# Transformer layer with two attention kinds, Strassen-style feed-forward and norms

A Trainium2 kernel in Tile, and a series of changes to it. Each change is traced through the code, then its result is given.

The kernel runs one transformer layer on a [1024, 1024] activation: two kinds of attention heads, an output projection, a gated feed-forward with a short convolution, and RMS norms. The projection and feed-forward products are made from float32r high and low parts by the three matmuls of `mm3`; ScalarE mostly writes the high part, and GpSimd or VectorE subtracts it from the source to give the low part. The feed-forward uses a Strassen-like scheme of seven products per step: `produce` fills `wspl` pair tiles from raw weights in `wraw` and sums in `sp_`, running ahead of the matmuls along `stream`. Products land in one-bank PSUM tiles of `ps_u` and `ps_p`, and in the down projection `tt` adds them into, or subtracts them from, the sixteen `y[m, c]` tiles. Dependencies between tile accesses and the slots of each tag order the engines, while the SP queue, which carries most DMAs, is kept in code order by `tc.manual_schedule`.

## The inputs

The reference program's inputs, by name, type and shape:

~~~text
x: float32 [1, 1024, 1024]
attn_norm_g: float32 [1, 1024]
w_in: float32 [1, 1024, 3080]
forget_bias: float32 [1, 8]
fox_out_g: float32 [1, 512]
sb_out_g: float32 [1, 512]
w_out: float32 [1, 1024, 1024]
ffn_norm_g: float32 [1, 1024]
w_up: float32 [1, 1024, 5632]
conv_w: float32 [1, 3, 5632]
conv_b: float32 [1, 5632]
w_down: float32 [1, 2816, 1024]
final_norm_g: float32 [1024]
~~~

## The kernel

This version passes the check below. Parts that the changes do not touch are left out, as marked.

~~~python
from contextlib import ExitStack
from functools import partial
import concourse.bass as bass
import concourse.tile as tile
from concourse import mybir
from concourse.masks import make_identity
from concourse._compat import with_exitstack
F32 = mybir.dt.float32
F32R = mybir.dt.float32r
BF16 = mybir.dt.bfloat16
AF = mybir.ActivationFunctionType
ALU = mybir.AluOpType
PSUM = bass.MemoryType.PSUM
DRAM = bass.MemoryType.DRAM
P = 128
D = 1024
T = 1024
KT = D // P
TB = T // P
NPAIR = 8
NFOX = 4
DFF = 2816
NJ = DFF // P
NPRE = 3
KN = (4, 3, 3)
NCH = len(KN)
PLAIN = 2 * sum(KN)
EPS = 1e-6
NEG = -1.0e30
SCALE = 0.125
CHUNKS = {
# ... lines 32 to 40 left out
C_GA, C_GO, C_GF, C_GL, C_CB, C_CW = 0, 8, 16, 24, 32, 32 + 2 * NJ
NCOL = 32 + 8 * NJ
PORD = ("a11", "s2", "a22", "a12", "s1", "s3", "s4")
PORD_D = ("a11", "a22", "s1", "s2", "a12", "s4", "s3")
ONTO = {"s2": "a11", "s4": "s1", "s3": "a11"}
LO_UP = ("s3", "s1")
LO_FIRST = ("a11", "a22", "a12")
ORDER, ORDER_LAST = (0, 1, 3, 2), (0, 1, 3, 2)
LAG, LEAD, RATE, PAUSE, TRC = 3, 40.0, 1.327, 12.0, 0.67
UA = 3
PARTS = ((0, 512), (512, 256), (768, 256))
NORM_AT = ((1, 3), (2, 3), (3, 0))
ROWS_AT = ((1, 6), (2, 6), (3, 1))
FINISH_AT = ((3, 0), (3, 1), (3, 3))
POOL_ROWS = (1, 3, 5, 7)
def f32(ap):
    return ap.bitcast(F32)
@with_exitstack
def layer(ctx, tc, xT, wqk, wv0, wv, wout, wup, wdn, cols, fbias, yT):
    nc = tc.nc
    act = nc.scalar.activation
    ctx.enter_context(tc.manual_schedule(engines={mybir.EngineType.SP}))
    const = ctx.enter_context(tc.tile_pool(name="const", bufs=1))
    dram = ctx.enter_context(tc.tile_pool(name="dram", bufs=1, space=DRAM))
    wraw = ctx.enter_context(tc.tile_pool(name="wraw", bufs=2, side="right"))
    wspl = ctx.enter_context(tc.tile_pool(name="wspl", bufs=3, side="right"))
    ident = const.tile([P, P], F32, name="ident")
    identb = const.tile([P, P], BF16, name="identb")
    ones = const.tile([P, 1], F32, name="ones")
    mask_f = const.tile([P, P], BF16, name="mask_f")
    mask_s = const.tile([P, P], BF16, name="mask_s")
    def constants():
        make_identity(nc, ident)
        nc.vector.tensor_copy(identb, ident)
        nc.vector.memset(ones, 1.0)
        maskw = stg.tile([P, P], F32, name="maskw", tag="full")
        nc.gpsimd.memset(maskw, 0.0)
        nc.gpsimd.affine_select(maskw, maskw, pattern=[[-1, P]], compare_op=ALU.is_ge,
                                fill=NEG, base=0, channel_multiplier=1)
        nc.vector.tensor_copy(mask_f, maskw)
        nc.gpsimd.affine_select(maskw, maskw, pattern=[[-1, P]], compare_op=ALU.is_ge,
                                fill=NEG, base=-1, channel_multiplier=1)
        nc.vector.tensor_copy(mask_s, maskw)
    warm = const.tile([P, 1], F32, name="warm")
    nc.vector.memset(warm, 0.0)
    act(warm, warm, AF.Square)
    col = const.tile([P, NCOL], F32, name="col")
    nc.scalar.dma_start(col, cols)
    fb = const.tile([P, 8], F32, name="fb")
    nc.scalar.dma_start(fb, fbias.to_broadcast([P, 8]))
    rst = const.tile([P, TB], F32, name="rst")
    rg = [const.tile([P, TB], F32, name=f"rg{g}") for g in range(2)]
    ss = [const.tile([P, TB], F32, name=f"ss{g}") for g in range(2)]
    def gcol(base, k):
        return col[:, base + k:base + k + 1]
    wq = []
    class W:
        def __init__(self, src, n, pieces=4, act=False):
            self.act = act
            self.src, self.n, self.pieces, self.done = src, n, pieces, 0
            self.raw = self.hi = self.lo = None
            self.pool, self.tag, self.own = wspl, "w", False
            self.index = len(wq)
            wq.append(self)
        def dma(self, a=0, b=None):
            if self.raw is None:
                self.raw = wraw.tile([P, 1056], F32, name="wraw")
            elif a == 0:
                return
            b = b or self.n
            nc.sync.dma_start(self.raw[:, a:b], self.src[:, a:b])
        def split(self, upto):
            if self.done == 0 and upto > 0:
                self.dma()
                self.hi = self.pool.tile([P, self.n if self.own else 1056], F32R, name=self.tag + "h")
                self.lo = self.pool.tile([P, self.n if self.own else 1056], F32R, name=self.tag + "l")
            while self.done < upto:
                q = self.n // self.pieces
                sl = slice(self.done * q, (self.done + 1) * q)
                if self.act:
                    nc.scalar.copy(self.hi[:, sl], self.raw[:, sl])
                else:
                    nc.gpsimd.tensor_scalar(self.hi[:, sl], self.raw[:, sl], 1.0, 0.0, ALU.mult, ALU.add)
                nc.gpsimd.tensor_tensor(self.lo[:, sl], self.raw[:, sl], f32(self.hi[:, sl]), ALU.subtract)
                self.done += 1
        def get(self):
            self.split(self.pieces)
            return self.hi, self.lo
        def ahead(self, frac):
            for d in (1, 2):
                if self.index + d < len(wq):
                    n = wq[self.index + d]
                    n.dma()
                    if d == 1:
                        n.split(min(n.pieces, int(frac * n.pieces + 0.01)))
    def mm3(ps, ah, al, bh, bl, start, stop, more=False):
        nc.tensor.matmul(ps, ah, bh, start=start, stop=False, skip_group_check=more)
        nc.tensor.matmul(ps, ah, bl, start=False, stop=False, skip_group_check=more)
        nc.tensor.matmul(ps, al, bh, start=False, stop=stop, skip_group_check=more)
    small = ctx.enter_context(tc.tile_pool(name="small", bufs=4))
    def rsqrt_mean(out, ssum, n, width):
        v = small.tile([P, TB], F32, name="rs_v")[:, :n]
        s = small.tile([P, TB], F32, name="rs_s")[:, :n]
        nc.vector.tensor_scalar(v, ssum, 1.0 / width, EPS, ALU.mult, ALU.add)
        act(s, v, AF.Sqrt)
        nc.vector.reciprocal(s, s)
        t = small.tile([P, TB], F32, name="rs_t")[:, :n]
        nc.vector.tensor_tensor(t, s, s, ALU.mult)
        nc.vector.tensor_tensor(t, t, v, ALU.mult)
        nc.vector.tensor_scalar(t, t, -0.5, 1.5, ALU.mult, ALU.add)
        nc.vector.tensor_tensor(out, s, t, ALU.mult)
    def col_sums(ps, sq, ntb):
        for tb in range(ntb):
            nc.tensor.matmul(ps[:, tb:tb + 1], sq[:, tb * P:(tb + 1) * P], ones,
                             start=True, stop=True)
    def spread(ps, r, tb0, n):
        for j in range(n):
            nc.tensor.transpose(ps[:, j * P:(j + 1) * P],
                                r[:, tb0 + j:tb0 + j + 1].to_broadcast([P, P]), ident)
    def flat(ap):
        return ap.rearrange("p k c -> p (k c)")
    w_qk, w_v, w_o, w_up = {}, {}, {}, {}
    for p in range(NPAIR):
        if p and p % 2 == 0:
            for kh in range(2):
                w_v[p + kh] = W(flat(wv[p // 2 - 1, kh]), 1024)
# ... lines 167 to 178 left out
    ps_p = ctx.enter_context(tc.tile_pool(name="ps_p", bufs=2, space=PSUM))
    qkd = [dram.tile([2, P, T], F32, name=f"qkd{u}") for u in range(2 * NPAIR)]
    vd = [dram.tile([2, T, 2, P], F32, name=f"vd{j}") for j in range(NPAIR // 2)]
    od = [dram.tile([P, T], F32, name=f"od{p}") for p in range(NPAIR)]
    nfd = dram.tile([8, T], F32, name="nfd")
    x2d = [[dram.tile([P, 512], F32, name=f"x2d{m}_{c}") for c in range(2)] for m in range(KT)]
    x2f = [[dram.tile([P, 512], F32, name=f"x2f{m}_{c}") for c in range(2)] for m in range(KT)]
    td = [[dram.tile([P, 512], F32, name=f"td{p}_{i}") for i in range(7)] for p in range(NJ // 2)]
    xpool = ExitStack()
    xgp = xpool.enter_context(tc.tile_pool(name="xgp", bufs=1, side="right"))
    xh = [xgp.tile([P, T], F32R, name=f"xh{k}") for k in range(KT)]
    xl = [xgp.tile([P, T], F32R, name=f"xl{k}") for k in range(KT)]
    attn = ExitStack()
    stg = ctx.enter_context(tc.tile_pool(name="stg", bufs=2))
    rbc = const.tile([P, T], F32, name="rbc")
    qks = ExitStack()
    vsp = qks.enter_context(tc.tile_pool(name="vsp", bufs=3))
    def evac_qk(u, c, ps, pool=None):
        pool = pool or stg
        full = pool.tile([P, 512], F32, name="full")
        nc.vector.scalar_tensor_tensor(full, ps, SCALE if u % 2 == 0 else 1.0,
                                       rbc[:, c * 512:(c + 1) * 512], op0=ALU.mult, op1=ALU.mult)
        hl = pool.tile([P, 2, 512], F32R, name="hl")
        nc.scalar.copy(hl[:, 0, :], full)
        eng = nc.gpsimd if pool is stg else nc.vector
        eng.tensor_tensor(hl[:, 1, :], full, f32(hl[:, 0, :]), ALU.subtract)
        nc.sync.dma_start(qkd[u][:, :, c * 512:(c + 1) * 512].rearrange("h p t -> p h t"), f32(hl))
    def wslice(t, k, n=P):
        return t[:, k * n:(k + 1) * n]
    def qk_unit(u):
        w = w_qk[u]
        box = {}
        def step(c, k):
            if k == 0:
                box[c] = ps_p.tile([P, 512], F32, name="pj")
            wh, wl = w.get()
            sl = slice(c * 512, (c + 1) * 512)
            mm3(box[c], wslice(wh, k), wslice(wl, k), xh[k][:, sl], xl[k][:, sl],
                k == 0, k == KT - 1)
            w.ahead((c * KT + k + 1) / (2 * KT))
            if k == KT - 1:
                evac_qk(u, c, box[c])
# ... lines 221 to 223 left out
    yf = const.tile([P, TB, 8], F32, name="yf")
    def v_quarter(j):
        n = 264 if j == 0 else 256
        box = {}
        def step(tb, k0):
            if k0 == 0:
                box[tb] = ps_p.tile([P, 512], F32, name="pj")
# ... lines 231 to 243 left out
            vs = vsp.tile([P, 2, 4, 64], F32R, name="vs")
# ... lines 245 to 258 left out
    def forget_gate():
        def t(name):
            return small.tile([P, TB * 8], F32, name=name, bufs=1)
# ... lines 262 to 274 left out
    def forget_scan(pool, nm):
        l = fgt["l"]
        nf = stg.tile([8, T], F32, name="nf", tag="hl")
        for c2 in range(2):
            ps = pool.tile([P, 512], F32, name=nm)
# ... lines 280 to 282 left out
            lt = stg.tile([8, 512], F32, name="lt", tag="full")
# ... lines 284 to 287 left out
    with tc.tile_pool(name="ps_0", bufs=6, space=PSUM) as ps0, \
            tc.tile_pool(name="st0", bufs=4) as st0:
        sqa = st0.tile([P, T], F32, name="sqa", bufs=1)
        psq = {}
        xr = []
        for k in range(KT):
            xr.append(st0.tile([P, T], F32, name=f"xr{k}", bufs=1))
# ... lines 295 to 303 left out
        for k in range(KT):
# ... lines 305 to 312 left out
            else:
                sq = st0.tile([P, T], F32, name="sq", bufs=2)
# ... lines 315 to 319 left out
        for k in range(KT):
            if k == KT - 1:
                pss = ps0.tile([P, 512], F32, name="p0")
                col_sums(pss, sqa, TB)
                rsqrt_mean(rst, pss[:, :TB], TB, D)
            for u in range(2):
                wh, wl = w_qk[u].get()
                for c in range(2):
                    if k == 0:
                        psq[u, c] = ps0.tile([P, 512], F32, name="p0")
# ... lines 330 to 334 left out
        for c in range(2):
            pb = ps0.tile([P, 512], F32, name="p0")
# ... lines 337 to 341 left out
    fp = qks.enter_context(tc.tile_pool(name="fp", bufs=2))
    qkp = qks.enter_context(tc.tile_pool(name="qkp", bufs=2))
    vp = qks.enter_context(tc.tile_pool(name="vp", bufs=2))
    bcp = attn.enter_context(tc.tile_pool(name="bcp", bufs=1))
    ptp = attn.enter_context(tc.tile_pool(name="ptp", bufs=2))
    pp = attn.enter_context(tc.tile_pool(name="pp", bufs=4))
    op = attn.enter_context(tc.tile_pool(name="op", bufs=1))
    ps_s = attn.enter_context(tc.tile_pool(name="ps_s", bufs=3, space=PSUM))
    ps_t = attn.enter_context(tc.tile_pool(name="ps_t", bufs=2, space=PSUM))
    ps_o = attn.enter_context(tc.tile_pool(name="ps_o", bufs=1, space=PSUM))
    NQ = 2
    oacc = bcp.tile([P, T], F32, name="oacc")
    qi = []
    ptl = [[bcp.tile([P, 512], F32R, name=f"pt{n}{i}") for n in "hl"] for i in range(2)]
# ... lines 356 to 362 left out
    def defer(n, f):
        pend.append([n, f])
    def tick():
        run = []
        for e in pend:
            e[0] -= 1
            if e[0] < 0:
                run.append(e)
        for e in run:
            pend.remove(e)
            e[1]()
    def load_head(p, hb):
        while fill["ready"] < p:
            step_fill()
        h0 = hb * 64
        q = qkp.tile([P, T], F32R, name="q")
        kh = qkp.tile([P, T], F32R, name="kh")
        kl = qkp.tile([P, T], F32R, name="kl")
        nc.sync.dma_start(f32(q), qkd[2 * p][:, h0:h0 + 64, :])
        for s, t in enumerate((kh, kl)):
            for r in (0, 64):
                nc.sync.dma_start(f32(t[r:r + 64]), qkd[2 * p + 1][s, h0:h0 + 64, :])
        heads[p, hb] = [q, kh, kl, None, None]
    def load_v(p, hb):
        vt = vp.tile([P, TB, P], F32R, name="vt")
        nc.sync.dma_start(f32(vt), vd[p // 2][p % 2, :, hb, :].rearrange("(b t) c -> t b c", t=P))
        heads[p, hb][3] = vt
        if p < NFOX:
            fbt = fp.tile([P, T + 1], F32, name="fbt")[:, :T]
            hd = 2 * p + hb
            nc.sync.dma_start(fbt, nfd[hd:hd + 1, :].to_broadcast([P, T]))
            heads[p, hb][4] = fbt
        if hb == 0:
            heads["o", p] = op.tile([P, T], F32, name="ot")
    def score(p, hb, i, ws):
# ... lines 398 to 400 left out
        w = pp.tile([P, T], F32, name="w")
        ws[i] = w
        m = None
        if not fox:
            if len(qi) < NQ:
                qi.append(fp.tile([P, T + 1], F32, name="fbt"))
# ... lines 407 to 409 left out
        for c0, cn in CHUNKS[i]:
            s = ps_s.tile([P, 512], F32, name="s")
# ... lines 412 to 420 left out
            if fox:
                m2 = small.tile([P, 1], F32, name="m")
# ... lines 423 to 429 left out
        if fox:
            l = small.tile([P, 1], F32, name="l")
            act(w[:, :n], w[:, :n], AF.Exp, scale=-1.0, bias=m, accum_out=l)
            def rest():
                nc.vector.reciprocal(l, l)
                nc.gpsimd.tensor_scalar(w[:, :n], w[:, :n], l, 1.0, ALU.mult, ALU.mult)
        else:
            def rest():
                rev = slice(T - 1, T - n - 1 if n < T else None, -1)
                nc.vector.tensor_tensor_scan(qt[:, rev], qt[:, rev], qt[:, rev], 1.0, ALU.mult, ALU.bypass)
                nc.gpsimd.tensor_tensor(w[:, :n], w[:, :n], qt[:, T - n + 1:T + 1], ALU.mult)
        defer(0, rest)
    def trans(g, mm, ws, box):
        last = mm == g
        z = P if last else 0
        tp = ps_t.tile([P, 512], F32, name="tp")
# ... lines 446 to 454 left out
        else:
            ph = ptp.tile([P, 512], F32R, name="ph")
            pl = ptp.tile([P, 512], F32R, name="pl")
# ... lines 458 to 460 left out
    def pv(p, hb, g, mm, box):
        vt = heads[p, hb][3]
        if mm == 0:
            box["o"] = ps_o.tile([P, 256], F32, name="o")
# ... lines 465 to 470 left out
        if mm == g:
# ... lines 472 to 474 left out
            def fold():
                tm = op.tile([P, 256], F32, name="tm")
                nc.vector.tensor_copy(tm[r], o[r2])
                nc.vector.tensor_tensor(ot[r, g * 256:(g + 1) * 256], o[r], tm[r], ALU.add)
            defer(0, fold)
    def finish(p):
        ot = heads["o", p]
        g = 0 if p < NFOX else 1
        def go():
# ... lines 484 to 490 left out
            sq = pp.tile([P, T], F32, name="osq", tag="w")
# ... lines 492 to 499 left out
        def sums(sq, pool, nm):
            pss = pool.tile([P, 512], F32, name=nm)
            col_sums(pss, sq, TB)
            rsqrt_mean(rg[g], pss[:, :TB], TB, D // 2)
# ... lines 504 to 536 left out
    def group_spread(g, dst, pool, nm):
        for c in range(2):
            pb = pool.tile([P, 512], F32, name=nm)
            spread(pb, rg[g], 4 * c, 4)
            nc.scalar.copy(dst[:, c * 512:(c + 1) * 512], pb)
    def load_og(p, last=False):
        if p == NPAIR - 1:
            raw = heads["o", p]
        else:
            raw = stg.tile([P, T], F32, name="oraw", tag="hl")
            nc.sync.dma_start(raw, od[p])
        pool = fill["ogp"] if p < NFOX else fill["ogs"]
        hi = pool.tile([P, T], F32R, name=f"ogh{p}")
        lo = pool.tile([P, T], F32R, name=f"ogl{p}")
        act(hi, raw, AF.Copy, scale=gcol(C_GO, p))
        nc.vector.scalar_tensor_tensor(lo, raw, gcol(C_GO, p), f32(hi), op0=ALU.mult, op1=ALU.subtract)
        fill["og"][p] = (hi, lo)
    def open_out():
        xpool.close()
        fill["ogs"] = osx.enter_context(tc.tile_pool(name="ogs", bufs=1, side="right"))
        fill["ogp"] = ogf.enter_context(tc.tile_pool(name="ogp", bufs=1, side="right"))
        group_spread(0, rbc, ps_p, "pj")
        fill["og"] = {}
        for p in range(4):
            load_og(p)
    def out_step(part, m, c, k, ps):
        og = fill["og"]
        sl = slice(c * 512, (c + 1) * 512)
        w = w_o[part, m // 2]
        wh, wl = w.get()
        kk = (m % 2) * 4 + k
        oh, ol = og[k if part == 0 else 4 + k]
        mm3(ps, wslice(wh, kk), wslice(wl, kk), oh[:, sl], ol[:, sl], k == 0, k == 3)
        return w, sl
    def fox_out():
        box = {}
        def step(m, c, k):
            if c == 0 and k == 0:
                box["x"] = stg.tile([P, T], F32, name="xin", tag="hl")
                nc.sync.dma_start(box["x"], xT[m * P:(m + 1) * P, :])
            if k == 0:
                box["p"] = ps_p.tile([P, 512], F32, name="pj")
            w, sl = out_step(0, m, c, k, box["p"])
            w.ahead(((m % 2) * 8 + c * 4 + k + 1) / 16)
            if k == 3:
                t = stg.tile([P, 512], F32, name="t1", tag="full")
# ... lines 583 to 589 left out
    def fill_stream():
# ... lines 591 to 600 left out
        yield 0, open_out
        yield PAUSE, lambda: None
        yield from fox_out()
    fs = fill_stream()
    tf = ta = 0.0
    def step_fill():
        nonlocal tf
        nxt = next(fs, None)
        if nxt is None:
            return False
        tf += nxt[0]
        nxt[1]()
        return True
    def fill_to(t):
        while tf < t and step_fill():
            pass
    fill_to(10.0)
# ... lines 618 to 627 left out
    for m in range(2):
        box[m] = ps_p.tile([P, 512], F32, name="pj")
# ... lines 630 to 639 left out
    ogf.close()
    x2x = ExitStack()
    b1p = ctx.enter_context(tc.tile_pool(name="b1p", bufs=1))
    sp_ = ctx.enter_context(tc.tile_pool(name="sp_", bufs=1))
    x2p = x2x.enter_context(tc.tile_pool(name="x2p", bufs=1))
    ps_u = ctx.enter_context(tc.tile_pool(name="ps_u", bufs=6, space=PSUM))
    def halves(pool, name):
        return [[pool.tile([P, 512], F32R, name=f"{name}{n}{k}") for n in "hl"] for k in range(4)]
    b11, b21 = halves(b1p, "b11"), halves(b1p, "b21")
    x2 = {}
    def load_x2(m, c):
        x2[m, c] = x2p.tile([P, 512], F32, name=f"x2_{m}_{c}")
        nc.sync.dma_start(x2[m, c], x2d[m][c])
# ... lines 653 to 655 left out
    def bank():
        turn[0] += 1
        if (turn[0] - 1) % 8 < 6:
            return ps_u.tile([P, 512], F32, name="u")
        return ps_p.tile([P, 512], F32, name="pj")
    def norm_cols(sqs, n):
        pn = bank()
        for tb in range(n):
            for i, sq in enumerate(sqs):
                nc.tensor.matmul(pn[:, tb:tb + 1], sq[:, tb * P:(tb + 1) * P], ones,
                                 start=(i == 0), stop=(i == len(sqs) - 1))
        rr = small.tile([P, TB], F32, name="rr")
        rsqrt_mean(rr[:, :n], pn[:, :n], n, D)
        return rr
    def norm_rows(rr, n, dst):
        pb = bank()
        spread(pb, rr, 0, n)
        nc.scalar.copy(dst, pb[:, :n * P])
    def split(dst, src, eng=None):
        nc.scalar.copy(dst[0], src)
        (eng or nc.vector).tensor_tensor(dst[1], src, f32(dst[0]), ALU.subtract)
    def normed(k, c):
        t = x2[k, c]
        nc.vector.scalar_tensor_tensor(t, t, gcol(C_GF, k), rbc[:, c * 512:(c + 1) * 512],
                                       op0=ALU.mult, op1=ALU.mult)
        return t
    sqs = {}
    for c in range(2):
        sl = slice(c * 512, (c + 1) * 512)
        for m in range(KT):
            if (m, c) not in x2:
                load_x2(m, c)
            if c == 0:
                if m + 4 < KT and (m + 4, 0) not in x2:
                    load_x2(m + 4, 0)
                if m >= 4:
                    for q in (2 * m - 8, 2 * m - 7):
                        load_x2(q, 1)
            if c == 0 and m < 2:
                ps = box[m]
            else:
                ps = bank()
                for k in range(4):
                    w, _ = out_step(1 + c, m, c, k, ps)
                    w.ahead(((m % 2) * 4 + k + 1) / 8)
            t = stg.tile([P, 512], F32, name="t1", tag="full")
# ... lines 702 to 704 left out
            if m == 0:
                if c == 1:
                    rr = norm_cols(sqs[0], 4)
                sqa = x2p.tile([P, 512], F32, name="sqa")
                act(sqa, x2[m, c], AF.Square)
            else:
                sq = stg.tile([P, 512], F32, name="sq", tag="hl")
                act(sq, x2[m, c], AF.Square)
                if m < KT - 1:
                    nc.gpsimd.tensor_tensor(sqa, sqa, sq, ALU.add)
                else:
                    sqs[c] = (sqa, sq)
            if c == 1:
                if m == 1:
                    norm_rows(rr, 4, rbc[:, :512])
                elif m > 1:
                    for k in (m - 2,) if m < 6 else (2 * m - 8, 2 * m - 7):
                        f = normed(k, 0)
                        split(b11[k] if k < 4 else b21[k - 4], f)
    osx.close()
    tp_ = ctx.enter_context(tc.tile_pool(name="tblk", bufs=1, side="right"))
    t2, t4, t1, t3, b22 = (halves(tp_, n) for n in ("t2", "t4", "t1", "t3", "b22"))
    def product(w, o, b, n=4, onto=None):
        ps = onto or bank()
        wh, wl = w
        for k in range(n):
            sl = slice(o + k * P, o + (k + 1) * P)
            mm3(ps, wh[:, sl], wl[:, sl], b[k][0], b[k][1], k == 0 and onto is None, k == n - 1,
                onto is not None)
        return ps
    steps = [("u", j, 4) for j in range(NJ)] + [(c, mp, KN[c]) for c in range(NCH) for mp in range(KT // 2)]
    NS = len(steps)
    st = [dict() for _ in steps]
    def first(j):
        w = w_up[j]
        st[j]["m1"] = product(w.get(), 0, b11)
        w.ahead(0.5)
    def second(j):
        w = w_up[j]
        st[j]["m2"] = product(w.get(), 512, b21)
        w.ahead(1.0)
    first(0)
    rr = norm_cols(sqs[1], 4)
    for q in (3, 7):
        act(x2[q, 1], x2[q, 1], AF.Copy, scale=gcol(C_GF, q))
    norm_rows(rr, 4, rbc[:, 512:])
    first(1)
    first(2)
    stream = [(j, n) for j in range(NS) for n in (PORD if j < NJ else PORD_D)
              if j >= NPRE or n not in ("a11", "a12")]
    made, tiles, plain = {}, {}, {}
    pos = [0]
    def weights(j, half):
        c, i, kn = steps[j]
        if c == "u":
            return flat(wup[2 * i + half])
        o = (sum(KN[:c]) * KT + (2 * i + half) * kn) * 2 * P * P
        return wdn[o:o + 2 * kn * P * P].rearrange("(p c) -> p c", p=P)
    def raws(j):
        if j < NS and "g" not in st[j]:
            for n, half in (("v", 1), ("g", 0)):
                t = wraw.tile([P, 1056], F32, name="wraw")[:, :2 * P * steps[j][2]]
                st[j][n] = t
                nc.sync.dma_start(t, weights(j, half))
        if j == NS:
            for q in range(2):
                plain[q] = wraw.tile([P, 1056], F32, name="wraw")
                o = (PLAIN * KT + 8 * q) * P * P
                nc.sync.dma_start(plain[q][:, :1024],
                                  wdn[o:o + 8 * P * P].rearrange("(p c) -> p c", p=P))
    def sums(j):
        d = st[j]
        w = steps[j][2] * P
        g, v = d["g"], d["v"]
        for n in ("s1", "s2", "s3"):
            d[n] = sp_.tile([P, 512], F32, name=n)[:, :w]
        d["s4"] = d["s2"]
        nc.gpsimd.tensor_tensor(d["s1"], v[:, :w], v[:, w:], ALU.add)
        nc.gpsimd.tensor_tensor(d["s2"], d["s1"], g[:, :w], ALU.subtract)
    def sums2(j):
        d = st[j]
        w = steps[j][2] * P
        g, v = d["g"], d["v"]
        nc.gpsimd.tensor_tensor(d["s3"], g[:, :w], v[:, :w], ALU.subtract)
        nc.gpsimd.tensor_tensor(d["s4"], g[:, w:], d["s2"], ALU.subtract)
    def pair_tile():
        return wspl.tile([P, 1056], F32R, name="wh"), wspl.tile([P, 1056], F32R, name="wl")
    def produce(i):
        j, n = stream[i]
        if i % 2 == 0:
            tiles[i // 2] = pair_tile()
        h, l = tiles[i // 2]
        w = steps[j][2] * P
        o = (i % 2) * 512
        raws(j)
        d = st[j]
        if n[0] == "s" and "s1" not in d:
            sums(j)
        src = {"a11": lambda: d["g"][:, :w], "a12": lambda: d["g"][:, w:],
               "a22": lambda: d["v"][:, w:]}.get(n, lambda: d[n])()
        nc.scalar.copy(h[:, o:o + w], src)
        eng = nc.vector if j > NJ or n in (LO_UP if j < NJ else LO_FIRST) else nc.gpsimd
        eng.tensor_tensor(l[:, o:o + w], src, f32(h[:, o:o + w]), ALU.subtract)
        made[j, n] = ((h, l), o)
        if n == "s2":
            sums2(j)
        if n == ("a12" if j >= NPRE else "a22"):
            raws(j + 1)
    def plain_split(q):
        h, l = pair_tile()
        for o in (0, 512):
            sl = slice(o, o + 512)
            nc.scalar.copy(h[:, sl], plain[q][:, sl])
            (nc.vector if o else nc.gpsimd).tensor_tensor(l[:, sl], plain[q][:, sl], f32(h[:, sl]), ALU.subtract)
        plain[q] = (h, l)
    def ahead_to(i):
        while pos[0] < min(i + 1, len(stream)):
            produce(pos[0])
            pos[0] += 1
# ... lines 824 to 827 left out
    for j in range(2):
        hold[j] = stg.tile([P, T], F32, name="hold", tag="hl")
        nc.scalar.copy(hold[j][:, :512], st[j]["m1"])
    def hi(dst, src):
        nc.scalar.copy(dst[0], src)
    def lo(dst, src):
        nc.vector.tensor_tensor(dst[1], src, f32(dst[0]), ALU.subtract)
    def c11(j):
        nc.vector.tensor_tensor(hold[j][:, 512:], st[j]["m2"], hold[j][:, :512], ALU.add)
    x4 = {}
    for k in range(4):
        f12, f22, f11, f21 = x2[k, 1], x2[k + 4, 1], x2[k, 0], x2[k + 4, 0]
        for q in (k, k + 4):
            if q in (3, 7):
                nc.gpsimd.tensor_tensor(x2[q, 1], x2[q, 1], rbc[:, 512:], ALU.mult)
            else:
                normed(q, 1)
        nc.vector.tensor_tensor(f11, f12, f11, ALU.subtract)
        if k:
            lo(t2[k - 1], x4[k - 1])
        if k == 2:
            x4[k] = x2p.tile([P, 512], F32, name="sqa")
        else:
            x4[k] = stg.tile([P, 512], F32, name="t2f", tag="full")
        nc.vector.tensor_tensor(x4[k], f22, f11, ALU.subtract)
        hi(t2[k], x4[k])
        nc.vector.tensor_tensor(f21, x4[k], f21, ALU.subtract)
# ... lines 855 to 880 left out
    upp = up.enter_context(tc.tile_pool(name="upp", bufs=1))
    for j in range(NPRE):
        m1[j] = upp.tile([P, 512], F32, name="m1s", bufs=UA)
        ua[j] = upp.tile([P, T], F32, name="ua", bufs=UA)
# ... lines 885 to 890 left out
    def conv(t, u, us):
        cw = C_CW + 3 * u
        act(t, us, AF.Identity, scale=col[:, cw + 2:cw + 3], bias=gcol(C_CB, u))
        for s, tap in ((1, 1), (2, 0)):
            nc.vector.scalar_tensor_tensor(t[:, s:], us[:, :T - s], col[:, cw + tap:cw + tap + 1],
                                           t[:, s:], op0=ALU.mult, op1=ALU.add)
# ... lines 897 to 901 left out
    def stage(upphase):
        i = buf["n"] % 6
        buf["n"] += 1
        if upphase:
            if i in (0, 1):
                if i == 0:
                    buf["ua"] = upp.tile([P, T], F32, name="ua", bufs=UA)
                return buf["ua"][:, i * 512:(i + 1) * 512]
            if i in (3, 5):
                return upp.tile([P, 512], F32, name="m1s", bufs=UA)
        elif i % 3:
            if i % 3 == 1:
                buf["hl"] = stg.tile([P, T], F32, name="hl", tag="hl")
            return buf["hl"][:, (i % 3 - 1) * 512:(i % 3) * 512]
        return stg.tile([P, 512], F32, name="ffr", tag="full")
    def operand(dst, src, upphase, eng=None):
        raw = stage(upphase)
        nc.sync.dma_start(raw, src)
        split(dst, raw, eng)
    def operands(n, c, upphase):
        for i in range(KN[c]):
            operand(bmat[n][i], td[sum(KN[:c]) + i][kind[n]], upphase,
                    nc.gpsimd if i == 0 else None)
    def save(p, n, t):
        nc.sync.dma_start(td[p][kind[n]], t)
    def combine(p, fe, fo):
# ... lines 928 to 931 left out
        x1 = stg.tile([P, 512], F32, name="x1", tag="full")
        tt(x1, b12_, b11_, ALU.subtract)
        save(p, "s1", x1)
        x2_ = stg.tile([P, 512], F32, name="x2", tag="full")
# ... lines 936 to 939 left out
        x4 = stg.tile([P, 512], F32, name="x4", tag="full")
# ... lines 941 to 943 left out
    for j in range(NJ):
        d = st[j]
        for n in PORD:
# ... lines 947 to 952 left out
            if n == "a11":
                m1[j] = upp.tile([P, 512], F32, name="m1s", bufs=UA)
                nc.scalar.copy(m1[j], ps)
            elif n == "s2":
                u2 = upp.tile([P, 512], F32, name="u2")
# ... lines 958 to 960 left out
            elif n == "s1":
                u4 = upp.tile([P, 512], F32, name="u4")
                tt(u4, ps, u2, ALU.add)
                m5 = ps
            elif n == "s3":
                u3 = upp.tile([P, 512], F32, name="u3")
                ub = upp.tile([P, T], F32, name="ub")
                tt(u3, ps, u2, ALU.add)
                tt(ub[:, 512:], m5, u3, ALU.add)
                tt(ub[:, :512], u3, m4, ALU.subtract)
            elif n == "a12":
                ua[j] = upp.tile([P, T], F32, name="ua", bufs=UA)
                tt(ua[j][:, :512], ps, m1[j], ALU.add)
            elif n == "s4":
                tt(ua[j][:, 512:], ps, u4, ALU.add)
            if j == NJ - 1:
                operands(n, 0, True)
        tv = upp.tile([P, T], F32, name="tv")
        conv(tv, 2 * j + 1, ub)
        tg = stg.tile([P, T], F32, name="tg", tag="hl")
        conv(tg, 2 * j, ua[j])
        act(tg, tg, AF.Silu)
        tt(tg, tg, tv, ALU.mult)
        if j % 2 == 0:
            prev = tg
        elif j < PLAIN:
            combine(j // 2, prev, tg)
        if j >= PLAIN and j < NJ - 1:
            for c in range(2):
                nc.sync.dma_start(td[j // 2][2 * (j % 2) + c], tg[:, c * 512:(c + 1) * 512])
    up.close()
    buf["n"] = 0
    fin = ctx.enter_context(tc.tile_pool(name="fin", bufs=1))
    y = {}
    for m in range(KT):
        for c in range(2):
            y[m, c] = fin.tile([P, 512], F32, name=f"y{m}_{c}")
    def load_y(mp):
        for m in (2 * mp, 2 * mp + 1):
            for c in range(2):
                nc.sync.dma_start(y[m, c], x2f[m][c])
        if mp == 1:
            for c in range(2):
                nc.sync.dma_start(td[-1][2 + c], tg[:, c * 512:(c + 1) * 512])
    spare = [t[n] for n in range(KN[1], 4) for t in (b11, t2, t4, b21, t1, t3)]
    rest = {}
    for s in range(NJ, NS):
        c, mp, kn = steps[s]
        ev, od_ = 2 * mp, 2 * mp + 1
        on = {}
        for n in PORD_D:
            ahead_to(idx + 4)
            if s == NS - 1 and n == PORD_D[3]:
                plain_split(0)
            if s == NS - 1 and n == PORD_D[-1]:
                plain_split(1)
            w, o = made[s, n]
            idx += 1
            ps = on[n] = product(w, o, bmat[n], kn, on.get(ONTO.get(n)))
            if c == 0 and n == PORD_D[0]:
                if mp == 0:
                    load_y(0)
                elif mp < KT // 2 - 1:
                    load_y(mp + 1)
            if c == 0 and mp == 0 and n == PORD_D[3]:
                load_y(1)
            if n in ("a11", "a12"):
                tt(y[ev, 0], ps, y[ev, 0], ALU.add)
            elif n == "a22":
                tt(y[od_, 0], y[od_, 0], ps, ALU.subtract)
            elif n in ("s2", "s4"):
                tt(y[ev, 1], ps, y[ev, 1], ALU.add)
            else:
                tt(y[od_, 1], ps, y[od_, 1], ALU.add)
                if n == "s3":
                    tt(y[od_, 0], ps, y[od_, 0], ALU.add)
            if mp == KT // 2 - 1 and c < NCH - 1:
                operands(n, c + 1, False)
            if c == 1 and mp == 1 and kind[n] < 4:
                i = kind[n]
                rest[i // 2, i % 2] = spare[i]
                operand(spare[i], td[-1][i], False)
    sqp, rrs = {}, {}
    def norm_part(i):
        rrs[i] = norm_cols(sqp[i], PARTS[i][1] // P)
    def rows_part(i):
        norm_rows(rrs[i], PARTS[i][1] // P, rbc[:, PARTS[i][0]:sum(PARTS[i])])
    def finish_part(i):
        t0, tn = PARTS[i]
        rb = rbc[:, t0:t0 + tn]
        h, o = t0 // 512, t0 % 512
        for m in range(KT):
            t = y[m, h][:, o:o + tn]
            if m in POOL_ROWS:
                nc.gpsimd.tensor_tensor(t, t, rb, ALU.mult)
            else:
                nc.vector.scalar_tensor_tensor(t, t, gcol(C_GL, m), rb, op0=ALU.mult, op1=ALU.mult)
            eng = nc.scalar if i == len(PARTS) - 1 and m % 2 == 0 else nc.sync
            eng.dma_start(yT[m * P:(m + 1) * P, t0:t0 + tn], t)
    def events(i, m):
        for places, f in ((NORM_AT, norm_part), (ROWS_AT, rows_part), (FINISH_AT, finish_part)):
            for q, at in enumerate(places):
                if at == (i, m):
                    f(q)
    for i, (t0, tn) in enumerate(PARTS):
        h, o = t0 // 512, t0 % 512
        sqa = sp_.tile([P, 512], F32, name=f"s{i % 2 + 1}")[:, :tn]
        for m in range(KT):
            events(i, m)
            ps = bank()[:, :tn]
            wh, wl = plain[m // 4]
            for r in range(2):
# ... lines 1073 to 1077 left out
            sq = stg.tile([P, T], F32, name="sq", tag="hl")[:, :tn]
            act(sqa if m == 0 else sq, v, AF.Square)
            if 0 < m < KT - 1:
                tt(sqa, sqa, sq, ALU.add)
# ... lines 1082 to 1086 left out
_INS = ["xT", "wqk", "wv0", "wv", "wout", "wup", "wdn", "cols", "fbias"]
_OUTS = [((D, T), "float32")]
def _layout(x, attn_norm_g, w_in, forget_bias, fox_out_g, sb_out_g, w_out,
            ffn_norm_g, w_up, conv_w, conv_b, w_down, final_norm_g):
    import numpy as np
    w_in, w_out, w_up, w_down = (np.asarray(a)[0] for a in (w_in, w_out, w_up, w_down))
    sb = 3 * 512 + 8
    def unit(w, c0, n=P, k0=0, kn=KT):
        return w[k0 * P:(k0 + kn) * P, c0:c0 + n].reshape(kn, P, n).transpose(1, 0, 2)
    wqk = []
    for p in range(NPAIR):
        b = p * P if p < NFOX else sb + (p - NFOX) * P
        wqk += [unit(w_in, b), unit(w_in, b + 512)]
    vc = [1024, 1280, sb + 1024, sb + 1280]
    wf = np.concatenate([w_in[:, 1024:1280], w_in[:, 1536:1544]], axis=1)
    wv0 = np.stack([unit(wf, 0, 264, 4 * kh, 4) for kh in range(2)])
    wv = np.stack([np.stack([unit(w_in, vc[j], 256, 4 * kh, 4) for kh in range(2)]) for j in (1, 2, 3)])
    wo = w_out.reshape(2, 4, P, 4, 2, P).transpose(0, 3, 2, 4, 1, 5).reshape(2, 4, P, 1024)
    wup = []
    for j in range(NJ):
        wup += [unit(w_up, j * P), unit(w_up, DFF + j * P)]
    wd = w_down.reshape(NJ, P, KT, P)
    wdn, k0 = [], 0
    for kn in KN:
        q = wd[k0:k0 + 2 * kn].reshape(kn, 2, P, KT, P).transpose(3, 2, 1, 0, 4)
        wdn.append(q.reshape(-1))
        k0 += 2 * kn
    wdn.append(wd[PLAIN:].reshape(2, P, 2, 4, P).transpose(2, 1, 3, 0, 4).reshape(-1))
    def cols(v):
        return np.asarray(v).reshape(-1, P).T
    def gv(v):
        return np.asarray(v).reshape(2, NJ, P).transpose(2, 1, 0)
    cw = np.stack([gv(conv_w[0][t]) for t in range(3)], axis=-1)
    c = np.concatenate([cols(attn_norm_g[0]), cols(fox_out_g[0]), cols(sb_out_g[0]),
                        cols(ffn_norm_g[0]), cols(final_norm_g),
                        gv(conv_b[0]).reshape(P, -1), cw.reshape(P, -1)], axis=1)
    return {"xT": np.asarray(x)[0].T, "wqk": np.stack(wqk), "wv0": wv0, "wv": wv, "wout": wo,
            "wup": np.stack(wup), "wdn": np.concatenate(wdn), "cols": c,
            "fbias": np.asarray(forget_bias)}
def kernel(**inputs):
    import numpy as _np
    import concourse.bacc as _bacc
    import concourse.tile as _tile
    from concourse import mybir as _mybir
    from concourse.bass_utils import run_bass_kernel_spmd as _run
    laid = _layout(**{k: _np.asarray(v) for k, v in inputs.items()})
    nc = _bacc.Bacc("TRN2", target_bir_lowering=False, num_devices=1)
    arrays, args = {}, []
    for name in _INS:
        a = _np.ascontiguousarray(laid[name])
        arrays[f"in_{name}_dram"] = a
        args.append(nc.dram_tensor(f"in_{name}_dram", a.shape, _mybir.dt.from_np(a.dtype), kind="ExternalInput").ap())
    for i, (shape, dtype) in enumerate(_OUTS):
        dt = _mybir.dt.from_np(_np.dtype(dtype))
        args.append(nc.dram_tensor(f"out_{i}_dram", shape, dt, kind="ExternalOutput").ap())
# ... lines 1142 to 1144 left out
    y = r.results[0]["out_0_dram"]
    return _np.ascontiguousarray(_np.asarray(y).T)[None]
~~~

## The check

Each version is built for the chip and then run in the instruction-level simulator with its race detector on. The run must end, and the outputs must be finite and agree with the reference within bounds. A version can fail by a data race (a PSUM bank conflict among them), a semaphore race, a deadlock, NaN or inf, wrong values, a read of memory that it has not written, or a refusal by the build. The simulator fills memory that was never written with NaN and refuses most reads of bytes that still belong to an earlier tile. Tile gives a tile its slot at its first write; tiles of one tag take their slots in the order in which the code first writes them, while other ready work may be reordered; a deadlock over slots is found when the kernel is built.

## Change 1, to the kernel above

~~~diff
--- before.py
+++ after.py
@@ -121,7 +121,8 @@
                     nc.scalar.copy(self.hi[:, sl], self.raw[:, sl])
                 else:
                     nc.gpsimd.tensor_scalar(self.hi[:, sl], self.raw[:, sl], 1.0, 0.0, ALU.mult, ALU.add)
-                nc.gpsimd.tensor_tensor(self.lo[:, sl], self.raw[:, sl], f32(self.hi[:, sl]), ALU.subtract)
+                eng = nc.vector if self.act else nc.gpsimd
+                eng.tensor_tensor(self.lo[:, sl], self.raw[:, sl], f32(self.hi[:, sl]), ALU.subtract)
                 self.done += 1
         def get(self):
             self.split(self.pieces)
@@ -641,6 +642,7 @@
     x2x = ExitStack()
     b1p = ctx.enter_context(tc.tile_pool(name="b1p", bufs=1))
     sp_ = ctx.enter_context(tc.tile_pool(name="sp_", bufs=1))
+    stp = ctx.enter_context(tc.tile_pool(name="stp", bufs=7))
     x2p = x2x.enter_context(tc.tile_pool(name="x2p", bufs=1))
     ps_u = ctx.enter_context(tc.tile_pool(name="ps_u", bufs=6, space=PSUM))
     def halves(pool, name):
~~~

The change moves the `lo` subtraction of `W.split` from GpSimd to VectorE for weights with `self.act` set, and opens a seven-buffer pool `stp` between `sp_` and `x2p`. Two things are to be checked: whether each VectorE write of `self.lo` is ordered after the ScalarE write of `self.hi` without a circular wait over `wspl` slots, and whether `stp`, as used, leaves the later pools enough SBUF.

Each piece of `W.split` writes `self.hi[:, sl]`, then `self.lo[:, sl]` from `self.raw[:, sl]` and `f32(self.hi[:, sl])`. With `self.act` set, the first is `nc.scalar.copy` and the second now runs on `nc.vector`. The bitcast names the same bytes, so the read after write is tracked and VectorE waits for ScalarE. Both inputs start at partition 0, so the different-quadrant hazard on the Trainium skill's page "VectorE: DVE Perf Modes" does not arise.

Tags `wh` and `wl` keep three `wspl` slots each. Their first writes stand in the same code order, and `mm3` reads them on TensorE. The subtraction needs what it needed on GpSimd: `raw`, `hi` and a slot. Only SP is scheduled by hand, so a subtraction without a slot does not hold back ready VectorE work such as the `evac_qk` read of PSUM. No new wait closes a circle.

The name `stp` is new, and its one line only opens the pool. Slots are counted per tag; with no tile there is no tag, so seven buffers take 0 bytes and `x2p` keeps its room.

Verdict: it passes the check.

Result: the version passed the check.

## Change 2, to the kernel above

~~~diff
--- before.py
+++ after.py
@@ -62,7 +62,7 @@
     ctx.enter_context(tc.manual_schedule(engines={mybir.EngineType.SP}))
     const = ctx.enter_context(tc.tile_pool(name="const", bufs=1))
     dram = ctx.enter_context(tc.tile_pool(name="dram", bufs=1, space=DRAM))
-    wraw = ctx.enter_context(tc.tile_pool(name="wraw", bufs=2, side="right"))
+    wraw = ctx.enter_context(tc.tile_pool(name="wraw", bufs=4, side="right"))
     wspl = ctx.enter_context(tc.tile_pool(name="wspl", bufs=3, side="right"))
     ident = const.tile([P, P], F32, name="ident")
     identb = const.tile([P, P], BF16, name="identb")
@@ -640,7 +640,7 @@
     ogf.close()
     x2x = ExitStack()
     b1p = ctx.enter_context(tc.tile_pool(name="b1p", bufs=1))
-    sp_ = ctx.enter_context(tc.tile_pool(name="sp_", bufs=1))
+    sp_ = ctx.enter_context(tc.tile_pool(name="sp_", bufs=2))
     x2p = x2x.enter_context(tc.tile_pool(name="x2p", bufs=1))
     ps_u = ctx.enter_context(tc.tile_pool(name="ps_u", bufs=6, space=PSUM))
     def halves(pool, name):
@@ -724,8 +724,8 @@
     osx.close()
     tp_ = ctx.enter_context(tc.tile_pool(name="tblk", bufs=1, side="right"))
     t2, t4, t1, t3, b22 = (halves(tp_, n) for n in ("t2", "t4", "t1", "t3", "b22"))
-    def product(w, o, b, n=4, onto=None):
-        ps = onto or bank()
+    def product(w, o, b, n=4, onto=None, pool=None):
+        ps = onto or (pool.tile([P, 512], F32, name="u" if pool is ps_u else "pj") if pool else bank())
         wh, wl = w
         for k in range(n):
             sl = slice(o + k * P, o + (k + 1) * P)
@@ -750,8 +750,16 @@
     norm_rows(rr, 4, rbc[:, 512:])
     first(1)
     first(2)
-    stream = [(j, n) for j in range(NS) for n in (PORD if j < NJ else PORD_D)
+    units = [(j,) for j in range(NJ)] + [(j, j + 1) for j in range(NJ, NS, 2)]
+    stream = [(j, n) for q in units for n in (PORD if q[0] < NJ else PORD_D) for j in q
               if j >= NPRE or n not in ("a11", "a12")]
+    follow = {}
+    for q, r in zip(units, units[1:] + [(NS,)]):
+        if len(q) == len(r):
+            follow.update({j: (i,) for j, i in zip(q, r)})
+        else:
+            follow.update({j: () for j in q})
+            follow[q[-1]] = r
     made, tiles, plain = {}, {}, {}
     pos = [0]
     def weights(j, half):
@@ -809,7 +817,8 @@
         if n == "s2":
             sums2(j)
         if n == ("a12" if j >= NPRE else "a22"):
-            raws(j + 1)
+            for q in follow[j]:
+                raws(q)
     def plain_split(q):
         h, l = pair_tile()
         for o in (0, 512):
@@ -1004,26 +1013,22 @@
                 nc.sync.dma_start(td[-1][2 + c], tg[:, c * 512:(c + 1) * 512])
     spare = [t[n] for n in range(KN[1], 4) for t in (b11, t2, t4, b21, t1, t3)]
     rest = {}
-    for s in range(NJ, NS):
-        c, mp, kn = steps[s]
-        ev, od_ = 2 * mp, 2 * mp + 1
+    for unit in units[NJ:]:
+        c, _, kn = steps[unit[0]]
+        last = steps[unit[-1]][1] == KT // 2 - 1
         on = {}
-        for n in PORD_D:
+        for at, (n, s) in enumerate((n, s) for n in PORD_D for s in unit):
+            mp = steps[s][1]
+            ev, od_ = 2 * mp, 2 * mp + 1
             ahead_to(idx + 4)
-            if s == NS - 1 and n == PORD_D[3]:
-                plain_split(0)
-            if s == NS - 1 and n == PORD_D[-1]:
-                plain_split(1)
+            if s >= NS - 2 and at in (10, 12):
+                plain_split(at // 2 - 5)
             w, o = made[s, n]
             idx += 1
-            ps = on[n] = product(w, o, bmat[n], kn, on.get(ONTO.get(n)))
-            if c == 0 and n == PORD_D[0]:
-                if mp == 0:
-                    load_y(0)
-                elif mp < KT // 2 - 1:
-                    load_y(mp + 1)
-            if c == 0 and mp == 0 and n == PORD_D[3]:
-                load_y(1)
+            ps = on[s, n] = product(w, o, bmat[n], kn, on.get((s, ONTO.get(n))),
+                                    pool=ps_p if n in ("a22", "a12") else ps_u)
+            if c == 0 and unit[0] == NJ and at in (0, 2, 6, 10):
+                load_y(at // 3)
             if n in ("a11", "a12"):
                 tt(y[ev, 0], ps, y[ev, 0], ALU.add)
             elif n == "a22":
@@ -1034,9 +1039,11 @@
                 tt(y[od_, 1], ps, y[od_, 1], ALU.add)
                 if n == "s3":
                     tt(y[od_, 0], ps, y[od_, 0], ALU.add)
-            if mp == KT // 2 - 1 and c < NCH - 1:
+            if s != unit[-1]:
+                continue
+            if last and c < NCH - 1:
                 operands(n, c + 1, False)
-            if c == 1 and mp == 1 and kind[n] < 4:
+            if c == 1 and not last and kind[n] < 4:
                 i = kind[n]
                 rest[i // 2, i % 2] = spare[i]
                 operand(spare[i], td[-1][i], False)
@@ -1130,7 +1137,8 @@
     from concourse import mybir as _mybir
     from concourse.bass_utils import run_bass_kernel_spmd as _run
     laid = _layout(**{k: _np.asarray(v) for k, v in inputs.items()})
-    nc = _bacc.Bacc("TRN2", target_bir_lowering=False, num_devices=1)
+    nc = _bacc.Bacc("TRN2", target_bir_lowering=False, num_devices=1,
+                    dynamic_dma_scratch_size=1024)
     arrays, args = {}, []
     for name in _INS:
         a = _np.ascontiguousarray(laid[name])
~~~

The change runs the down projection in interleaved pairs of steps, deepens `wraw` and `sp_`, assigns products to `ps_u` or `ps_p` by name, and shrinks the DMA scratch. Two things are to be checked: whether both steps' raw tiles and sums fit the slots of `wraw` and `sp_`, and whether the `load_y(at // 3)` calls fill every `y[m, c]` before `tt` reads it.

`raws` takes one `wraw` tile for `v` and one for `g`, so a pair of steps needs 4, and `wraw` has 4. `follow[21]` is `(22, 23)`; afterwards `raws` for a step of the next pair runs after `a12` of the step two before it, the last item in `PORD_D` that reads `g` or `v`. `sums` takes one tile each of `s1`, `s2` and `s3`, and `sp_` has two of each. Both fit.

In the first pair `at` 0 is ("a11", 22) and `at` 1 is ("a11", 23). For `at` 0, 2, 6 and 10, `at // 3` gives 0, 0, 2, 3: `load_y(0)` runs twice and `load_y(1)` never. At `at` 1, `ev` is 2, and `tt(y[ev, 0], ps, y[ev, 0], ALU.add)` reads `y[2, 0]` with no write before it. `fin` opens after `up.close()`, so that tile lies on bytes that `upp` tiles such as `ua` held. A chip would add stale values.

Two more faults come later: the second `load_y(0)` erases the sum in `y[0, 0]` at `at` 2, and `td[-1][2 + c]` stays unwritten until `c == 1` reads it.

Verdict: it reads memory that it has not written, or goes out of bounds.

Result: the version read memory that it had not written, or went out of bounds.

~~~text
RuntimeError: Attempt to read data for sbuf tensor y2_0_11277 (id: 1584) accessed memory that's potentially conflicting with
  - ua_11244 (line 917, id: 1575)
~~~

## Change 3, to the kernel above

~~~diff
--- before.py
+++ after.py
@@ -62,7 +62,7 @@
     ctx.enter_context(tc.manual_schedule(engines={mybir.EngineType.SP}))
     const = ctx.enter_context(tc.tile_pool(name="const", bufs=1))
     dram = ctx.enter_context(tc.tile_pool(name="dram", bufs=1, space=DRAM))
-    wraw = ctx.enter_context(tc.tile_pool(name="wraw", bufs=2, side="right"))
+    wraw = ctx.enter_context(tc.tile_pool(name="wraw", bufs=4, side="right"))
     wspl = ctx.enter_context(tc.tile_pool(name="wspl", bufs=3, side="right"))
     ident = const.tile([P, P], F32, name="ident")
     identb = const.tile([P, P], BF16, name="identb")
@@ -640,7 +640,7 @@
     ogf.close()
     x2x = ExitStack()
     b1p = ctx.enter_context(tc.tile_pool(name="b1p", bufs=1))
-    sp_ = ctx.enter_context(tc.tile_pool(name="sp_", bufs=1))
+    sp_ = ctx.enter_context(tc.tile_pool(name="sp_", bufs=2))
     x2p = x2x.enter_context(tc.tile_pool(name="x2p", bufs=1))
     ps_u = ctx.enter_context(tc.tile_pool(name="ps_u", bufs=6, space=PSUM))
     def halves(pool, name):
@@ -724,8 +724,8 @@
     osx.close()
     tp_ = ctx.enter_context(tc.tile_pool(name="tblk", bufs=1, side="right"))
     t2, t4, t1, t3, b22 = (halves(tp_, n) for n in ("t2", "t4", "t1", "t3", "b22"))
-    def product(w, o, b, n=4, onto=None):
-        ps = onto or bank()
+    def product(w, o, b, n=4, onto=None, pool=None):
+        ps = onto or (pool.tile([P, 512], F32, name="u" if pool is ps_u else "pj") if pool else bank())
         wh, wl = w
         for k in range(n):
             sl = slice(o + k * P, o + (k + 1) * P)
@@ -750,8 +750,16 @@
     norm_rows(rr, 4, rbc[:, 512:])
     first(1)
     first(2)
-    stream = [(j, n) for j in range(NS) for n in (PORD if j < NJ else PORD_D)
+    units = [(j,) for j in range(NJ)] + [(j, j + 1) for j in range(NJ, NS, 2)]
+    stream = [(j, n) for q in units for n in (PORD if q[0] < NJ else PORD_D) for j in q
               if j >= NPRE or n not in ("a11", "a12")]
+    follow = {}
+    for q, r in zip(units, units[1:] + [(NS,)]):
+        if len(q) == len(r):
+            follow.update({j: (i,) for j, i in zip(q, r)})
+        else:
+            follow.update({j: () for j in q})
+            follow[q[-1]] = r
     made, tiles, plain = {}, {}, {}
     pos = [0]
     def weights(j, half):
@@ -809,7 +817,8 @@
         if n == "s2":
             sums2(j)
         if n == ("a12" if j >= NPRE else "a22"):
-            raws(j + 1)
+            for q in follow[j]:
+                raws(q)
     def plain_split(q):
         h, l = pair_tile()
         for o in (0, 512):
@@ -1004,26 +1013,22 @@
                 nc.sync.dma_start(td[-1][2 + c], tg[:, c * 512:(c + 1) * 512])
     spare = [t[n] for n in range(KN[1], 4) for t in (b11, t2, t4, b21, t1, t3)]
     rest = {}
-    for s in range(NJ, NS):
-        c, mp, kn = steps[s]
-        ev, od_ = 2 * mp, 2 * mp + 1
+    for unit in units[NJ:]:
+        c, _, kn = steps[unit[0]]
+        last = steps[unit[-1]][1] == KT // 2 - 1
         on = {}
-        for n in PORD_D:
+        for at, (n, s) in enumerate((n, s) for n in PORD_D for s in unit):
+            mp = steps[s][1]
+            ev, od_ = 2 * mp, 2 * mp + 1
             ahead_to(idx + 4)
-            if s == NS - 1 and n == PORD_D[3]:
-                plain_split(0)
-            if s == NS - 1 and n == PORD_D[-1]:
-                plain_split(1)
+            if s >= NS - 2 and at in (10, 12):
+                plain_split(at // 2 - 5)
             w, o = made[s, n]
             idx += 1
-            ps = on[n] = product(w, o, bmat[n], kn, on.get(ONTO.get(n)))
-            if c == 0 and n == PORD_D[0]:
-                if mp == 0:
-                    load_y(0)
-                elif mp < KT // 2 - 1:
-                    load_y(mp + 1)
-            if c == 0 and mp == 0 and n == PORD_D[3]:
-                load_y(1)
+            ps = on[s, n] = product(w, o, bmat[n], kn, on.get((s, ONTO.get(n))),
+                                    pool=ps_p if n in ("a22", "a12") else ps_u)
+            if c == 0 and unit[0] == NJ and at in (0, 1, 6, 10):
+                load_y((0, 1, 6, 10).index(at))
             if n in ("a11", "a12"):
                 tt(y[ev, 0], ps, y[ev, 0], ALU.add)
             elif n == "a22":
@@ -1034,9 +1039,11 @@
                 tt(y[od_, 1], ps, y[od_, 1], ALU.add)
                 if n == "s3":
                     tt(y[od_, 0], ps, y[od_, 0], ALU.add)
-            if mp == KT // 2 - 1 and c < NCH - 1:
+            if s != unit[-1]:
+                continue
+            if last and c < NCH - 1:
                 operands(n, c + 1, False)
-            if c == 1 and mp == 1 and kind[n] < 4:
+            if c == 1 and not last and kind[n] < 4:
                 i = kind[n]
                 rest[i // 2, i % 2] = spare[i]
                 operand(spare[i], td[-1][i], False)
@@ -1130,7 +1137,8 @@
     from concourse import mybir as _mybir
     from concourse.bass_utils import run_bass_kernel_spmd as _run
     laid = _layout(**{k: _np.asarray(v) for k, v in inputs.items()})
-    nc = _bacc.Bacc("TRN2", target_bir_lowering=False, num_devices=1)
+    nc = _bacc.Bacc("TRN2", target_bir_lowering=False, num_devices=1,
+                    dynamic_dma_scratch_size=1024)
     arrays, args = {}, []
     for name in _INS:
         a = _np.ascontiguousarray(laid[name])
~~~

The change interleaves down-projection steps in pairs, with more `wraw` and `sp_` buffers, products placed by name, a smaller DMA scratch and `load_y` calls at four positions. Two things are to be checked: whether the `load_y` calls fill every `y[m, c]` before `tt` reads it, and whether the `ps_u` banks kept in `on[s, n]` for `ONTO` can be held for both steps without a circular wait.

The first unit is `(22, 23)`, with `mp` 0 and 1. `load_y((0, 1, 6, 10).index(at))` calls `load_y` with 0, 1, 2 and 3, each filling two rows `m` and both `c`: 16 tiles. At `at` 0 it precedes the `tt` on `y[0, 0]`; at `at` 1 it precedes the `tt` on `y[2, 0]`. Rows 4 to 7 are loaded at `at` 6 and 10, before unit `(24, 25)` uses them. Every `y[m, c]` is written before it is read.

A unit takes four `ps_u` tiles: `a11` at `at` 0 and 1, `s1` at 4 and 5. By `ONTO`, `s2` and `s3` add to `a11`, and `s4` adds to `s1`, with no `start`, which the Trainium skill's page "PSUM — Partial Sum Buffer" says accumulates on set bits. Each tile is a 2 KiB bank with one group.

Four of six banks are held; the next unit's `a11` pair fits in the other two. Its `s1` pair needs banks whose last `tt` stands in the unit before. `a12` takes the `ps_p` slots of `a22`, read by `tt` at 2 and 3. Each of these waits points to earlier code, so no circle forms over the banks.

Verdict: it passes the check.

Result: the version passed the check.

## Change 4, on top of change 3

~~~diff
--- before.py
+++ after.py
@@ -48,6 +48,7 @@
 ORDER, ORDER_LAST = (0, 1, 3, 2), (0, 1, 3, 2)
 LAG, LEAD, RATE, PAUSE, TRC = 3, 40.0, 1.327, 12.0, 0.67
 UA = 3
+YIELD = 70
 PARTS = ((0, 512), (512, 256), (768, 256))
 NORM_AT = ((1, 3), (2, 3), (3, 0))
 ROWS_AT = ((1, 6), (2, 6), (3, 1))
@@ -62,7 +63,7 @@
     ctx.enter_context(tc.manual_schedule(engines={mybir.EngineType.SP}))
     const = ctx.enter_context(tc.tile_pool(name="const", bufs=1))
     dram = ctx.enter_context(tc.tile_pool(name="dram", bufs=1, space=DRAM))
-    wraw = ctx.enter_context(tc.tile_pool(name="wraw", bufs=4, side="right"))
+    wraw = ctx.enter_context(tc.tile_pool(name="wraw", bufs=2, side="right"))
     wspl = ctx.enter_context(tc.tile_pool(name="wspl", bufs=3, side="right"))
     ident = const.tile([P, P], F32, name="ident")
     identb = const.tile([P, P], BF16, name="identb")
~~~

The change sets `wraw` to two buffers instead of four, keeping the paired down-projection steps, and adds a constant `YIELD`. Two things are to be checked: whether the `g` and `v` tiles that `raws` requests for both steps of a pair can get `wraw` slots in the order of `stream`, and whether `plain[0]` and `plain[1]` can get theirs before `plain_split` reads them.

`follow[21]` is `(22, 23)`, so after `a12` of step 21 `raws` asks for `v` and `g` of 22, then `v` and `g` of 23: four tiles of a tag with two slots. Step 22 takes both. Items 0 to 147 of `stream` belong to the up steps (22 · 7 − 6), so `tiles[74]` holds `a11` of 22 and 23, `tiles[75]` their `a22`, `tiles[76]` their `s1` and `tiles[77]` their `s2`.

`wspl` has three slots, so `tiles[77]` waits for one of `tiles[74]` to `tiles[76]`. `tiles[75]` and `tiles[76]` cannot be freed first: SP keeps code order and `produce` runs ahead of the products, so the `operands` loads of `a22` and `s1` at step 21 stand behind the DMA of `g` of 23. That leaves `tiles[74]`. The second half of `tiles[74]` reads `g` of 23, whose DMA follows that of `v` of 23, so step 23 needs both `wraw` slots. `v` of 23 cannot make way, since `sums2(23)` reads it together with `g` of 23. Yet `g` of 22 is still to be read for `a12` of 22, whose `tiles[78]` comes after `tiles[77]`. The circle closes: `wraw` slot, `tiles[78]`, `tiles[77]`, `tiles[74]`, `g` of 23, `wraw` slot.

`plain[0]` and `plain[1]` are requested only by `raws(34)`, after `a12` of step 33, so the build stops before them. `YIELD` only binds a number.

Verdict: it deadlocks.

Result: the version deadlocked.

~~~text
DeadlockException: Deadlock detected!
Tile wraw_10999 (needed by I-11000, InstDMACopy from kernel.py::777) is waiting for a slot of tag 'wraw' (without tag= or offset=, a tile's tag is its name) of pool 'wraw' (bufs=2); all of that tag's slots are held by wraw_10995, wraw_10997.
Tile wh_11343 (needed by I-11345, InstTensorCopy from kernel.py::814) is waiting for a slot of tag 'wh' (without tag= or offset=, a tile's tag is its name) of pool 'wspl' (bufs=3); all of that tag's slots are held by wh_11124, wh_11190, wh_11289.
If the tiles on a line above must be live at the same time, raise bufs= for their tag or give some of them another tag.
  line 1151, in kernel: with _tile.TileContext(nc) as tc:
~~~

## Change 5, on top of change 3

~~~diff
--- before.py
+++ after.py
@@ -793,8 +793,9 @@
         d = st[j]
         w = steps[j][2] * P
         g, v = d["g"], d["v"]
-        nc.gpsimd.tensor_tensor(d["s3"], g[:, :w], v[:, :w], ALU.subtract)
-        nc.gpsimd.tensor_tensor(d["s4"], g[:, w:], d["s2"], ALU.subtract)
+        eng = nc.vector if j < 2 or j >= NJ else nc.gpsimd
+        eng.tensor_tensor(d["s3"], g[:, :w], v[:, :w], ALU.subtract)
+        eng.tensor_tensor(d["s4"], g[:, w:], d["s2"], ALU.subtract)
     def pair_tile():
         return wspl.tile([P, 1056], F32R, name="wh"), wspl.tile([P, 1056], F32R, name="wl")
     def produce(i):
@@ -811,7 +812,7 @@
         src = {"a11": lambda: d["g"][:, :w], "a12": lambda: d["g"][:, w:],
                "a22": lambda: d["v"][:, w:]}.get(n, lambda: d[n])()
         nc.scalar.copy(h[:, o:o + w], src)
-        eng = nc.vector if j > NJ or n in (LO_UP if j < NJ else LO_FIRST) else nc.gpsimd
+        eng = nc.vector if j < 2 or j >= NJ or n in LO_UP else nc.gpsimd
         eng.tensor_tensor(l[:, o:o + w], src, f32(h[:, o:o + w]), ALU.subtract)
         made[j, n] = ((h, l), o)
         if n == "s2":
@@ -1027,8 +1028,8 @@
             idx += 1
             ps = on[s, n] = product(w, o, bmat[n], kn, on.get((s, ONTO.get(n))),
                                     pool=ps_p if n in ("a22", "a12") else ps_u)
-            if c == 0 and unit[0] == NJ and at in (0, 1, 6, 10):
-                load_y((0, 1, 6, 10).index(at))
+            if c == 0 and unit[0] == NJ and at in (0, 2, 6, 10):
+                load_y(at // 3)
             if n in ("a11", "a12"):
                 tt(y[ev, 0], ps, y[ev, 0], ALU.add)
             elif n == "a22":
~~~

The change moves `sums2` to VectorE for the first two and the down-projection steps, changes which engine computes the low parts in `produce`, and renumbers the `load_y` calls. Two things are to be checked: whether the `load_y` calls fill every `y[m, c]` before `tt` reads it, and whether the write of `d["s4"]` over `d["s2"]` comes after every read of the old `s2`.

In the first unit, `(22, 23)`, `at` counts products with the step varying fastest: `at` 0 is ("a11", 22) and `at` 1 is ("a11", 23). The calls now stand at 0, 2, 6 and 10, and `at // 3` makes them `load_y(0)`, `load_y(0)`, `load_y(2)` and `load_y(3)`. Rows 2 and 3 are never loaded. At `at` 1, `mp` is 1 and `ev` is 2, so `tt(y[ev, 0], ps, y[ev, 0], ALU.add)` is the first access to `y[2, 0]` and reads it. `fin` was opened after `up.close()`, over bytes that `upp` tiles such as `ua` occupied; a chip would sum leftovers there.

The repeated `load_y(0)` at `at` 2 also overwrites the sum made at `at` 0, and skipping `mp == 1` leaves `td[-1][2 + c]` unwritten for the `c == 1` steps. Both lie after `at` 1.

At the other place, `produce` reads `d["s2"]` in the ScalarE copy and the low-part subtraction before it calls `sums2`. The `s4` line reads `s2` element by element into the same tile, and the tracked write after read orders it on VectorE too. That place holds.

Verdict: it reads memory that it has not written, or goes out of bounds.

Result: the version read memory that it had not written, or went out of bounds.

~~~text
RuntimeError: Attempt to read data for sbuf tensor y2_0_11277 (id: 1584) accessed memory that's potentially conflicting with
  - ua_11244 (line 918, id: 1575)
~~~
